# Reordering the first weight-pair work on the Pool and Scalar queues of the Strassen-style FFN up-projection

A Trainium2 kernel in raw Bass, reviewed for correctness before it was run.

## The reference

~~~python
import math
import jax, jax.numpy as jnp
from jax import lax
import numpy as np
D_MODEL = 1024
BATCH = 1
SEQ = 1024
DEPTH = 1
D_MIX = 2 * D_MODEL
D_CONV = D_MIX // 2
D_LRU = D_MIX - D_CONV
CONV_GROUPS = 8
LRU_HEADS = 8
LRU_HEAD_DIM = D_LRU // LRU_HEADS
CONV_KERNEL = 31
SHORT_CONV = 4
LRU_C = 8.0
D_IN = 3 * D_CONV + 2 * D_LRU
EPS = 1e-6
def rmsnorm(x, g):
    xf = x.astype(jnp.float32)
    y = xf * lax.rsqrt(jnp.mean(xf * xf, axis=-1, keepdims=True) + EPS)
    return (y * g.astype(jnp.float32)).astype(x.dtype)
def layernorm(x, g, b):
    xf = x.astype(jnp.float32)
    mu = jnp.mean(xf, axis=-1, keepdims=True)
    var = jnp.mean(jnp.square(xf - mu), axis=-1, keepdims=True)
    y = (xf - mu) * lax.rsqrt(var + EPS)
    return (y * g.astype(jnp.float32) + b.astype(jnp.float32)).astype(x.dtype)
def causal_depthwise_conv(v, w, b):
    k, ch = w.shape
    y = lax.conv_general_dilated(
        v, w.astype(v.dtype)[:, None, :], window_strides=(1,),
        padding=[(k - 1, 0)], dimension_numbers=("NWC", "WIO", "NWC"),
        feature_group_count=ch)
    return y + b.astype(v.dtype)
def linear_scan(a, bx):
    def step(h, inp):
        a_t, b_t = inp
        h = a_t * h + b_t
        return h, h
    h0 = jnp.zeros((a.shape[0], a.shape[2]), jnp.float32)
    _, hs = lax.scan(step, h0, (jnp.swapaxes(a, 0, 1), jnp.swapaxes(bx, 0, 1)))
    return jnp.swapaxes(hs, 0, 1)
def first_inputs(seed: int = 0) -> dict:
    key = jax.random.key(seed)
    ks = jax.random.split(key, 24)
    f32 = jnp.float32
    nrm = lambda k, s, sc: (jax.random.normal(k, s, f32) * sc)
    x = jax.random.normal(ks[0], (BATCH, SEQ, D_MODEL), f32)
    c = jax.random.normal(ks[1], (BATCH, D_MODEL), f32)
    norm_g = 1.0 + nrm(ks[2], (DEPTH, D_MODEL), 0.05)
    mod_w = nrm(ks[3], (DEPTH, D_MODEL, 3 * D_MODEL), 0.5 * D_MODEL ** -0.5)
    mod_b = nrm(ks[4], (DEPTH, 3 * D_MODEL), 0.02)
    w_in = nrm(ks[5], (DEPTH, D_MODEL, D_IN), D_MODEL ** -0.5)
    dw_w = nrm(ks[6], (DEPTH, CONV_KERNEL, D_CONV), CONV_KERNEL ** -0.5)
    dw_b = nrm(ks[7], (DEPTH, D_CONV), 0.02)
    cln_g = 1.0 + nrm(ks[8], (DEPTH, D_CONV), 0.05)
    cln_b = nrm(ks[9], (DEPTH, D_CONV), 0.02)
    pw2_w = nrm(ks[10], (DEPTH, D_CONV, D_CONV), D_CONV ** -0.5)
    pw2_b = nrm(ks[11], (DEPTH, D_CONV), 0.02)
    sc_w = nrm(ks[12], (DEPTH, SHORT_CONV, D_LRU), SHORT_CONV ** -0.5)
    sc_b = nrm(ks[13], (DEPTH, D_LRU), 0.02)
    wr = nrm(ks[14], (DEPTH, LRU_HEADS, LRU_HEAD_DIM, LRU_HEAD_DIM), LRU_HEAD_DIM ** -0.5)
    br = nrm(ks[15], (DEPTH, D_LRU), 0.02)
    wi = nrm(ks[16], (DEPTH, LRU_HEADS, LRU_HEAD_DIM, LRU_HEAD_DIM), LRU_HEAD_DIM ** -0.5)
    bi = nrm(ks[17], (DEPTH, D_LRU), 0.02)
    a0 = jax.random.uniform(ks[18], (DEPTH, D_LRU), f32, 0.9, 0.999)
    s = a0 ** (1.0 / LRU_C)
    lam = jnp.log(s) - jnp.log1p(-s)
    w_out = nrm(ks[19], (DEPTH, D_MIX, D_MODEL), D_MIX ** -0.5)
    final_g = 1.0 + nrm(ks[20], (D_MODEL,), 0.05)
    return {"x": x, "c": c, "norm_g": norm_g, "mod_w": mod_w, "mod_b": mod_b,
            "w_in": w_in, "dw_w": dw_w, "dw_b": dw_b, "cln_g": cln_g, "cln_b": cln_b,
            "pw2_w": pw2_w, "pw2_b": pw2_b, "sc_w": sc_w, "sc_b": sc_b,
            "wr": wr, "br": br, "wi": wi, "bi": bi, "lam": lam,
            "w_out": w_out, "final_g": final_g}
def first_block(x, c, norm_g, mod_w, mod_b, w_in, dw_w, dw_b, cln_g, cln_b,
              pw2_w, pw2_b, sc_w, sc_b, wr, br, wi, bi, lam, w_out, final_g):
    bsz, seq, _ = x.shape
    c_act = jax.nn.silu(c)
    for l in range(DEPTH):
        mod = c_act @ mod_w[l] + mod_b[l]
        shift, scale, gate = jnp.split(mod, 3, axis=-1)
        h = rmsnorm(x, norm_g[l]) * (1.0 + scale[:, None, :]) + shift[:, None, :]
        u = h @ w_in[l]
        cv, cg, cs, lx, ls = jnp.split(
            u, [D_CONV, 2 * D_CONV, 3 * D_CONV, 3 * D_CONV + D_LRU], axis=-1)
        v = cv * jax.nn.sigmoid(cg)
        v = causal_depthwise_conv(v, dw_w[l], dw_b[l])
        v = jax.nn.silu(layernorm(v, cln_g[l], cln_b[l]))
        v = v @ pw2_w[l] + pw2_b[l]
        y_conv = v * jax.nn.silu(cs)
        xs = causal_depthwise_conv(lx, sc_w[l], sc_b[l])
        xh = xs.reshape(bsz, seq, LRU_HEADS, LRU_HEAD_DIM)
        r = jax.nn.sigmoid(jnp.einsum("bshd,hde->bshe", xh, wr[l]).reshape(bsz, seq, D_LRU) + br[l])
        i = jax.nn.sigmoid(jnp.einsum("bshd,hde->bshe", xh, wi[l]).reshape(bsz, seq, D_LRU) + bi[l])
        log_a = (-LRU_C * r.astype(jnp.float32)
                 * jax.nn.softplus(-lam[l].astype(jnp.float32)))
        a = jnp.exp(log_a)
        mult = jnp.sqrt(-jnp.expm1(2.0 * log_a))
        bx = mult * (i * xs).astype(jnp.float32)
        hs = linear_scan(a, bx).astype(x.dtype)
        y_lru = hs * jax.nn.silu(ls)
        y = jnp.concatenate([y_conv, y_lru], axis=-1) @ w_out[l]
        x = x + (1.0 + gate[:, None, :]) * y
    return rmsnorm(x, final_g)
GRID_W = 64
CTX_LEN = 256
N_MIXERS = 2
M_HEADS = 4
M_DV = D_MODEL // M_HEADS
M_DK = M_DV // 2
M_CHUNK = 128
M_PROJ = 2 * M_HEADS * M_DK + 2 * M_HEADS * M_DV + 4 * M_HEADS
F_GROUPS = 8
F_GROUP_DIM = D_MODEL // F_GROUPS
FFN_DIM = 2816
CONV_W = 3
def rmsnorm_2(x, g):
    x32 = x.astype(jnp.float32)
    y = x32 * lax.rsqrt(jnp.mean(x32 * x32, axis=-1, keepdims=True) + EPS)
    return (y * g.astype(jnp.float32)).astype(x.dtype)
def modulate(h, shift, scale):
    return h * (1 + scale[..., None, :]) + shift[..., None, :]
def _ctx_stream_needed(layer):
    return any(j % N_MIXERS == 0 for j in range(layer + 1, DEPTH))
def mlstm_project(h, w_in, b_in):
    B, T, _ = h.shape
    hk, hv = M_HEADS * M_DK, M_HEADS * M_DV
    p = h @ w_in + b_in
    q, k, v, o, gates = jnp.split(p, [hk, 2 * hk, 2 * hk + hv, 2 * hk + 2 * hv], axis=-1)
    def heads(t, d):
        return t.reshape(B, T, M_HEADS, d).transpose(0, 2, 1, 3).astype(jnp.float32)
    q = heads(q, M_DK)
    k = heads(k, M_DK) * (M_DK ** -0.5)
    v = heads(v, M_DV)
    g = gates.astype(jnp.float32).reshape(B, T, 4, M_HEADS).transpose(2, 0, 3, 1)
    fwd = (g[0], jax.nn.log_sigmoid(g[1]))
    bwd = (g[2], jax.nn.log_sigmoid(g[3]))
    return q, k, v, o, fwd, bwd
def mlstm_zero_state(B):
    return (jnp.zeros((B, M_HEADS, M_DK, M_DV), jnp.float32),
            jnp.zeros((B, M_HEADS, M_DK), jnp.float32),
            jnp.zeros((B, M_HEADS), jnp.float32))
def mlstm_chunk_scan(q, k, v, logi, logf, state0, with_outputs):
    B, H, T, _ = q.shape
    L = M_CHUNK
    nc = T // L
    def chunks(t):
        return jnp.moveaxis(t.reshape((B, H, nc, L) + t.shape[3:]), 2, 0)
    tri = jnp.tril(jnp.ones((L, L), dtype=bool))
    def step(carry, inp):
        C, n, m = carry
        qc, kc, vc, li, lf = inp
        b = jnp.cumsum(lf, axis=-1)
        bL = b[..., -1]
        g_s = bL[..., None] - b + li
        m_new = jnp.maximum(bL + m, jnp.max(g_s, axis=-1))
        a = jnp.exp(bL + m - m_new)
        ws = jnp.exp(g_s - m_new[..., None])
        C_new = a[..., None, None] * C + jnp.einsum('bhs,bhsd,bhse->bhde', ws, kc, vc)
        n_new = a[..., None] * n + jnp.einsum('bhs,bhsd->bhd', ws, kc)
        if not with_outputs:
            return (C_new, n_new, m_new), None
        dmat = jnp.where(tri, b[..., :, None] - b[..., None, :] + li[..., None, :], -jnp.inf)
        inter = b + m[..., None]
        m_t = jnp.maximum(inter, jnp.max(dmat, axis=-1))
        w_inter = jnp.exp(inter - m_t)
        s = jnp.einsum('bhtd,bhsd->bhts', qc, kc) * jnp.exp(dmat - m_t[..., None])
        num = w_inter[..., None] * jnp.einsum('bhtd,bhde->bhte', qc, C) + jnp.einsum('bhts,bhse->bhte', s, vc)
        den = w_inter * jnp.einsum('bhtd,bhd->bht', qc, n) + jnp.sum(s, axis=-1)
        h = num / jnp.maximum(jnp.abs(den), jnp.exp(-m_t))[..., None]
        return (C_new, n_new, m_new), h
    state, hs = lax.scan(step, state0, (chunks(q), chunks(k), chunks(v), chunks(logi), chunks(logf)))
    if with_outputs:
        hs = jnp.moveaxis(hs, 0, 2).reshape(B, H, T, M_DV)
    return hs, state
def mlstm_direction(q, k, v, gates, state0, reverse, with_outputs):
    logi, logf = gates
    if reverse:
        q, k, v = q[:, :, ::-1], k[:, :, ::-1], v[:, :, ::-1]
        logi, logf = logi[..., ::-1], logf[..., ::-1]
    h, state = mlstm_chunk_scan(q, k, v, logi, logf, state0, with_outputs)
    if reverse and with_outputs:
        h = h[:, :, ::-1]
    return h, state
def mlstm_readout(h, o, norm_g, w_out):
    B, H, T, _ = h.shape
    hn = h * lax.rsqrt(jnp.mean(h * h, axis=-1, keepdims=True) + EPS)
    hn = hn * norm_g.astype(jnp.float32).reshape(H, 1, M_DV)
    hn = hn.transpose(0, 2, 1, 3).reshape(B, T, H * M_DV)
    y = (hn * jax.nn.sigmoid(o.astype(jnp.float32))).astype(o.dtype)
    return y @ w_out
def mlstm_mixer(hx, hc, w_in, b_in, norm_g, w_out, ctx_outputs):
    B = hx.shape[0]
    s0 = mlstm_zero_state(B)
    qc, kc, vc, oc, gfc, gbc = mlstm_project(hc, w_in, b_in)
    hcf, st_f = mlstm_direction(qc, kc, vc, gfc, s0, False, ctx_outputs)
    hcb, st_b = mlstm_direction(qc, kc, vc, gbc, s0, True, ctx_outputs)
    qx, kx, vx, ox, gfx, gbx = mlstm_project(hx, w_in, b_in)
    hxf, _ = mlstm_direction(qx, kx, vx, gfx, st_f, False, True)
    hxb, _ = mlstm_direction(qx, kx, vx, gbx, st_b, True, True)
    yx = mlstm_readout(hxf + hxb, ox, norm_g, w_out)
    yc = mlstm_readout(hcf + hcb, oc, norm_g, w_out) if ctx_outputs else None
    return yx, yc
def fourier_mixer(h, w_out, b_out):
    B, T, D = h.shape
    hg = h.astype(jnp.float32).reshape(B, T, F_GROUPS, F_GROUP_DIM)
    y = jnp.real(jnp.fft.fft2(hg, axes=(1, 3), norm="ortho")).reshape(B, T, D).astype(h.dtype)
    return y @ w_out + b_out
def dwconv3(g, w, b, axis):
    n = g.shape[axis]
    pad = [(0, 0)] * g.ndim
    pad[axis] = (1, 1)
    gp = jnp.pad(g, pad)
    return (lax.slice_in_dim(gp, 0, n, axis=axis) * w[0]
            + lax.slice_in_dim(gp, 1, n + 1, axis=axis) * w[1]
            + lax.slice_in_dim(gp, 2, n + 2, axis=axis) * w[2] + b)
def conv_ffn(h, up_w, conv_w, conv_b, down_w, on_grid):
    u, g = jnp.split(h @ up_w, 2, axis=-1)
    if on_grid:
        B, T, F = g.shape
        rows = T // GRID_W
        g = dwconv3(g.reshape(B, rows, GRID_W, F), conv_w, conv_b, axis=2).reshape(B, T, F)
    else:
        g = dwconv3(g, conv_w, conv_b, axis=1)
    return (jax.nn.silu(g) * u) @ down_w
def second_inputs(seed: int = 0) -> dict:
    key = jax.random.key(seed)
    ks = jax.random.split(key, 24)
    D, F = D_MODEL, FFN_DIM
    NA = (DEPTH + N_MIXERS - 1) // N_MIXERS
    NB = DEPTH // N_MIXERS
    nrm = jax.random.normal
    x = nrm(ks[0], (BATCH, SEQ, D), jnp.float32)
    c = nrm(ks[1], (BATCH, D), jnp.float32)
    ctx = nrm(ks[2], (BATCH, CTX_LEN, D), jnp.float32)
    c_ctx = nrm(ks[3], (D,), jnp.float32)
    ada_w = nrm(ks[4], (DEPTH, D, 6 * D), jnp.float32) * D ** -0.5
    ada_b = 0.02 * nrm(ks[5], (DEPTH, 6 * D), jnp.float32)
    pre_mix_g = 1.0 + 0.05 * nrm(ks[6], (DEPTH, D), jnp.float32)
    post_mix_g = 1.0 + 0.05 * nrm(ks[7], (DEPTH, D), jnp.float32)
    pre_ffn_g = 1.0 + 0.05 * nrm(ks[8], (DEPTH, D), jnp.float32)
    post_ffn_g = 1.0 + 0.05 * nrm(ks[9], (DEPTH, D), jnp.float32)
    ffn_up_w = nrm(ks[10], (DEPTH, D, 2 * F), jnp.float32) * D ** -0.5
    ffn_conv_w = nrm(ks[11], (DEPTH, CONV_W, F), jnp.float32) * CONV_W ** -0.5
    ffn_conv_b = 0.02 * nrm(ks[12], (DEPTH, F), jnp.float32)
    ffn_down_w = nrm(ks[13], (DEPTH, F, D), jnp.float32) * F ** -0.5
    m_in_w = nrm(ks[14], (NA, D, M_PROJ), jnp.float32) * D ** -0.5
    lin_b = 0.02 * nrm(ks[15], (NA, M_PROJ - 4 * M_HEADS), jnp.float32)
    f_base = jnp.linspace(3.0, 6.0, M_HEADS, dtype=jnp.float32)
    gn = 0.1 * nrm(ks[16], (NA, 4, M_HEADS), jnp.float32)
    gate_b = gn + jnp.stack([jnp.zeros_like(f_base), f_base, jnp.zeros_like(f_base), f_base])[None]
    m_in_b = jnp.concatenate([lin_b, gate_b.reshape(NA, 4 * M_HEADS)], axis=-1)
    m_norm_g = 1.0 + 0.05 * nrm(ks[17], (NA, M_HEADS * M_DV), jnp.float32)
    m_out_w = nrm(ks[18], (NA, M_HEADS * M_DV, D), jnp.float32) * (M_HEADS * M_DV) ** -0.5
    f_out_w = nrm(ks[19], (NB, D, D), jnp.float32) * D ** -0.5
    f_out_b = 0.02 * nrm(ks[20], (NB, D), jnp.float32)
    return {"x": x, "c": c, "ctx": ctx, "c_ctx": c_ctx,
            "ada_w": ada_w, "ada_b": ada_b,
            "pre_mix_g": pre_mix_g, "post_mix_g": post_mix_g,
            "pre_ffn_g": pre_ffn_g, "post_ffn_g": post_ffn_g,
            "ffn_up_w": ffn_up_w, "ffn_conv_w": ffn_conv_w, "ffn_conv_b": ffn_conv_b,
            "ffn_down_w": ffn_down_w,
            "m_in_w": m_in_w, "m_in_b": m_in_b, "m_norm_g": m_norm_g, "m_out_w": m_out_w,
            "f_out_w": f_out_w, "f_out_b": f_out_b}
def second_block(x, c, ctx, c_ctx, ada_w, ada_b, pre_mix_g, post_mix_g, pre_ffn_g, post_ffn_g,
              ffn_up_w, ffn_conv_w, ffn_conv_b, ffn_down_w,
              m_in_w, m_in_b, m_norm_g, m_out_w, f_out_w, f_out_b):
    cx = jax.nn.silu(c)
    cc = jax.nn.silu(c_ctx)
    h_ctx = ctx
    for i in range(DEPTH):
        is_mlstm = (i % N_MIXERS) == 0
        j = i // N_MIXERS
        ctx_out = _ctx_stream_needed(i)
        sh1, sc1, g1, sh2, sc2, g2 = jnp.split(cx @ ada_w[i] + ada_b[i], 6, axis=-1)
        if is_mlstm or ctx_out:
            csh1, csc1, cg1, csh2, csc2, cg2 = jnp.split(cc @ ada_w[i] + ada_b[i], 6, axis=-1)
        hx = modulate(rmsnorm_2(x, pre_mix_g[i]), sh1, sc1)
        if is_mlstm:
            hc = modulate(rmsnorm_2(h_ctx, pre_mix_g[i]), csh1, csc1)
            yx, yc = mlstm_mixer(hx, hc, m_in_w[j], m_in_b[j], m_norm_g[j], m_out_w[j], ctx_out)
        else:
            yx = fourier_mixer(hx, f_out_w[j], f_out_b[j])
            if ctx_out:
                hc = modulate(rmsnorm_2(h_ctx, pre_mix_g[i]), csh1, csc1)
                yc = fourier_mixer(hc, f_out_w[j], f_out_b[j])
        x = x + g1[..., None, :] * rmsnorm_2(yx, post_mix_g[i])
        if ctx_out:
            h_ctx = h_ctx + cg1[..., None, :] * rmsnorm_2(yc, post_mix_g[i])
        hx = modulate(rmsnorm_2(x, pre_ffn_g[i]), sh2, sc2)
        yx = conv_ffn(hx, ffn_up_w[i], ffn_conv_w[i], ffn_conv_b[i], ffn_down_w[i], True)
        x = x + g2[..., None, :] * rmsnorm_2(yx, post_ffn_g[i])
        if ctx_out:
            hc = modulate(rmsnorm_2(h_ctx, pre_ffn_g[i]), csh2, csc2)
            yc = conv_ffn(hc, ffn_up_w[i], ffn_conv_w[i], ffn_conv_b[i], ffn_down_w[i], False)
            h_ctx = h_ctx + cg2[..., None, :] * rmsnorm_2(yc, post_ffn_g[i])
    return x
def setup_inputs(seed=0):
    out = dict(first_inputs(seed))
    for name, value in second_inputs(seed + 1).items():
        if name != "x":
            out[name + "_2"] = value
    return out
def reference(
    x, c, norm_g, mod_w, mod_b, w_in, dw_w, dw_b, cln_g, cln_b, pw2_w, pw2_b, sc_w, sc_b, wr,
    br, wi, bi, lam, w_out, final_g, c_2, ctx_2, c_ctx_2, ada_w_2, ada_b_2, pre_mix_g_2,
    post_mix_g_2, pre_ffn_g_2, post_ffn_g_2, ffn_up_w_2, ffn_conv_w_2, ffn_conv_b_2,
    ffn_down_w_2, m_in_w_2, m_in_b_2, m_norm_g_2, m_out_w_2, f_out_w_2, f_out_b_2,
):
    x = first_block(
        x, c, norm_g, mod_w, mod_b, w_in, dw_w, dw_b, cln_g, cln_b, pw2_w, pw2_b, sc_w, sc_b,
        wr, br, wi, bi, lam, w_out, final_g,
    )
    return second_block(
        x, c_2, ctx_2, c_ctx_2, ada_w_2, ada_b_2, pre_mix_g_2, post_mix_g_2, pre_ffn_g_2,
        post_ffn_g_2, ffn_up_w_2, ffn_conv_w_2, ffn_conv_b_2, ffn_down_w_2, m_in_w_2, m_in_b_2,
        m_norm_g_2, m_out_w_2, f_out_w_2, f_out_b_2,
    )
_drawn_inputs = setup_inputs
def setup_inputs(seed=0):
    import zlib
    import numpy as np
    out = dict(_drawn_inputs(seed))
    spreads = {}
    factors = {'dw_b': 3.961,
     'cln_b': 6.651,
     'pw2_b': 3.675,
     'br': 8.0,
     'bi': 5.924,
     'ffn_conv_b_2': 7.823}
    for name, (base, spread) in spreads.items():
        noise = np.random.default_rng([zlib.crc32(name.encode()), seed]).standard_normal(out[name].shape)
        drawn = base * np.exp(spread * noise) if base else spread * noise
        out[name] = __import__('jax').numpy.asarray(drawn.astype(out[name].dtype))
    for name, factor in factors.items():
        out[name] = (out[name] * factor).astype(out[name].dtype)
    return out
~~~

## The kernel before

This version passed the check below.

Parts that the change does not touch are left out, as marked.

~~~python
from contextlib import ExitStack
import concourse.bass as bass
from concourse import mybir
F32 = mybir.dt.float32
F32R = mybir.dt.float32r
ALU = mybir.AluOpType
ACT = mybir.ActivationFunctionType
ds = bass.ds
P = 128
EPS = 1e-6
BIG = 1e30
GRID = 64
def block_pair_kernel(nc, A, out):
    x, ctx = A["x"][0], A["ctx_2"][0]
    SEQ, D = x.shape
    CTX = ctx.shape[0]
    KD = D // P
    NT = SEQ // P
    NC = CTX // P
    TAPS = A["dw_w"].shape[1]
    SHORT = A["sc_w"].shape[1]
    FFN = A["ffn_down_w_2"].shape[1]
    KF = FFN // P
    HEADS, DK, DV = 4, P, D // 4
    ALL = CTX + SEQ
    NCH = ALL // P
    HQ = HEADS * DK
    MP = A["m_in_w_2"].shape[2]
    GATE_ROW = MP - 4 * HEADS
    LRU_C = 8.0
    SIDE = 5
    LOG1P_TERMS = 9
    VW = DV + 1
# ... lines 34 to 36 left out
    def dram(name, shape):
        return nc.dram_tensor(name, shape, F32).ap()
# ... lines 39 to 74 left out
    NST = (fill[0] + P - 1) // P
    with ExitStack() as ctxs:
        def sb(name, shape, dt=F32):
            return ctxs.enter_context(nc.sbuf_tensor(name, shape, dt))
        def sem(name):
            return ctxs.enter_context(nc.semaphore(name))
# ... lines 81 to 110 left out
        BEGIN_AT_ONE = ("cs_free0", "cs_free1", "res_free0", "res_free1", "msum_ok", "xs_ok",
# ... lines 112 to 116 left out
        with nc.sbuf_tensor("mod_tiles", [P, 2 * KD, SEQ], F32) as mod_t:
            pass
        XH = sb("XH", [P, KD, SEQ], F32R)
        XL = sb("XL", [P, KD, SEQ], F32R)
        with nc.sbuf_tensor("ctx_memory", [P, 4 * SEQ], F32) as ctx_mem:
            pass
        XCH = sb("XCH", [P, KD, CTX], F32R)
        XCL = sb("XCL", [P, KD, CTX], F32R)
# ... lines 125 to 128 left out
        with nc.sbuf_tensor("combined_tokens", [P, 4, KD // 2, SEQ // 2], F32R) as CT:
            pass
        B2 = sb("B2", [P, KD, SEQ])
        VP = SEQ + 32
        LP = SEQ + 4
        SCR = sb("SCR", [P, VP + LP + 5 * SEQ])
        PV = sb("PV", [P, NST * P])
        NJ = TAPS + SHORT + 6
        PJ = sb("PJ", [P, KD, NJ])
# ... lines 138 to 140 left out
        CA = sb("CA", [P, KD, 4])
        MOD = sb("MOD", [P, 3 * KD])
        ADA = sb("ADA", [P, 6 * KD, 2])
        SC = sb("SC", [P, 9, KD])
# ... lines 145 to 153 left out
        BD = sb("BD", [P, KD // 2])
        US = sb("US", [P, SEQ // 2])
        rec_t = [sb(f"rec{d}", [P, HEADS]) for d in range(2)]
        PS = [ctxs.enter_context(nc.psum_tensor(f"PS{b}", [P, SEQ], F32)) for b in range(4)]
        lxpad = SCR[:, VP:VP + LP]
        T = [SCR[:, 0:SEQ], SCR[:, VP:VP + SEQ]] + [SCR[:, VP + LP + SEQ * n:VP + LP + SEQ * (n + 1)] for n in range(5)]
        LS = T[0][:, 0:5 * 2 * HEADS * ALL // P].rearrange("p (q w) -> p q w", q=5)
# ... lines 161 to 165 left out
        EARLY, LATE = 2, 4
# ... lines 167 to 177 left out
        MOD_PS = PS[2][:, SEQ // 2:SEQ // 2 + 3 * KD]
        LATE_PS = PS[2][:, SEQ // 2:SEQ // 2 + LATE * KD]
# ... lines 180 to 183 left out
        HALF = SEQ // 2
        ORDER = sorted(range(NT), key=lambda c: (max(c, NT - 1 - c), -c))
# ... lines 186 to 191 left out
        H = [strips(mod_t[:, 0:KD, :], n) for n in range(4)] + [halves(ctx_mem[:, SEQ * n:SEQ * (n + 1)]) for n in range(4)]
        H_GATE = [strips(mod_t[:, KD:2 * KD, :], n) for n in range(4)] + [strips(B1, n) for n in range(4)]
        H_PS = (1, 1, 1, 2, 2, 3, 2, 3)
# ... lines 195 to 226 left out
        SUMS = 7
# ... lines 228 to 230 left out
        def channel(p):
            return PAIRS + p if p < 2 else p - 2
        def pcol(name, k=0):
            return PV[:, ds(k + col[name], 1)]
        def pvec(name, n):
            return PV[:, col[name]:col[name] + n]
        RF, RI, RB, RM, RZ, RO = (b2[0:36, ALL * n:ALL * (n + 1)] for n in range(6))
        UN = [b1[0:36, ALL * n:ALL * (n + 1)] for n in range(2, 6)] + [RB]
        stage = [b1[:, ALL * n:ALL * (n + 1)] for n in range(2)]
        RQ = [RI, RF, RO, RZ, RM]
        M = []
# ... lines 242 to 260 left out
        NCOL = 3 * 2 * HEADS
        COLS = b1[:, end:end + NCH * NCOL].rearrange("p (c n) -> p c n", n=NCOL)
        ECOL = b2[:, end:end + NCH * 4 * HEADS].rearrange("p (c n) -> p c n", n=4 * HEADS)
        ROWS = ctx_mem[0:NCOL, 0:ALL]
# ... lines 265 to 280 left out
        STEPS = TAPS - SIDE + 1
        AHEAD = 100
        SHARE = [17] * (KD - 2) + [13, (KD - 1) * STEPS + TAPS + 1 - AHEAD - 17 * (KD - 2) - 13]
        CONV_AT = [AHEAD + sum(SHARE[:i]) for i in range(KD + 1)]
        DVE_HIGH = 3
# ... lines 286 to 301 left out
        CX = Product(HQ // P)
        GxG, Gx = Product(1), Product(GATE_ROW // P)
        Q_TILES, KV_TILES = HQ // P, (HQ + D) // P
        PAIR = GxG.T % 2
        STORES = [(1 + Gx.n - n + 1) // 2 for n in range(2)]
        G5 = Product(2 * KD)
        G6 = Product(4, units=8, tiles=2)
        PAIRS, HK = KF - 2, KD // 2
        LAST_Q = 7 * PAIRS
        down = [(k, min(KD, KF - k)) for k in range(0, KF, KD)]
        G7 = [Product(KD * (1 + (k + kc == KF))) for k, kc in down]
        LAST, LAST_KC, OUT_T = len(down) - 1, down[-1][1], (T[2], T[4])
        LAST_UNIT = Product.unit
# ... lines 315 to 334 left out
        def recurrence(eng, prepare, heads, readout=None):
            def pair(k, at4, seq, seq_next, more=True):
# ... lines 337 to 339 left out
                heads(k, at4 // 2, at4 % 2, seq)
            assert NC == 2 and NT % 2 == 0
            prepare(0, 0, 0, False)
            for u in range(4):
                pair(0, u, False, u == 3)
            for y in range(2 * NT):
                pair(1 + y // 4, y % 4, True, True, y < 2 * NT - 1)
                if readout and y >= NT:
                    readout(y - NT)
        def is_final(x):
            return isinstance(x, int) and x >= 2 * NCH - 2
        def place_of(j, d):
            return ORDER.index(j if d == 0 else NT - 1 - j)
# ... lines 353 to 357 left out
        def _(sp):
# ... lines 359 to 446 left out
            def proj_unit(t, s):
                unit(GxG.U + t, (GxG.U + s) % 2, cols_of(m_in_w, 0, KD, MP - P if isinstance(t, int) and t == 0 else t * P + -P))
            def proj_store(t, s, ctx=False):
                sp.wait_ge(*at("proj_sb", t + 1))
# ... lines 451 to 467 left out
            W = ALL // 16
# ... lines 469 to 511 left out
            V_END = Q_TILES + KV_TILES
# ... lines 513 to 568 left out
            def raw_free(s, v):
                if s == 0:
                    sp.wait_ge(lo_done, G6.U + 9 + v)
                else:
                    sp.wait_ge(*at("q_lo", 7 * s - 5 + v))
                    sp.wait_ge(*at("s_ok", 4 * s))
            for s in range(PAIRS):
                for v in range(2):
                    raw_free(s, v)
# ... lines 578 to 580 left out
            for s in range(2):
                raw_free(PAIRS, s)
                unit(G7[0].U + s, (G7[0].U + s) % 2, cols_of(down_w, 0, KD, s * P))
            def act_load(n):
# ... lines 585 to 591 left out
            for g, (k0, kc) in enumerate(down):
# ... lines 593 to 595 left out
                else:
                    for t in range(2, KD):
                        if t == 5 and g == 0:
                            for h in range(2):
                                sp.dma_start(B2[:, :, HALF * h:HALF * (h + 1)], x3_d.rearrange("(k p) t -> p k t", p=P)[:, :, HALF * h:HALF * (h + 1)]).then_inc(ev("x3_in"), 16)
# ... lines 601 to 615 left out
        def _(pool):
# ... lines 617 to 708 left out
            nc.gpsimd.memset(T[4], 0.0).then_inc(ev("ssq_ok"), 1)
            nc.gpsimd.memset(T[6], 0.0).then_inc(ev("ssq_ok"), 1)
            low_tiles(G3)
            low_tiles(CX)
            low_tiles(GxG)
            low_tiles(Gx)
            def q2(j, d, slot):
                m = M[d]["slots"][slot]
                pool.wait_ge(*at("w_ok", 2 * j + (2 * NC + d + 1)))
                pool.wait_ge(*at("dc_ps", HEADS * 2 * j + HEADS * (2 * NC + d - 1)))
                tt(M[d]["q2"], m["q"], m["U"], ALU.mult).then_inc(ev("q2_ok"), 1)
            low(G5.U + 1, (G5.U + 1) % 2)
            with pool.Fori(0, NT // 2) as i:
                for u in range(2):
                    for d in range(2):
                        q2(2 * i + u, d, u)
            for n in range(4):
                pool.wait_ge(*at("xh_r", n + 1))
                tt(columns(XL, n), by_block(H[n]), columns(XH, n).bitcast(F32), ALU.subtract).then_inc(ev("xl_r"), 1)
            pool.wait_ge(*at("hrms", 4))
            nc.gpsimd.memset(ysum_t, 0.0).then_inc(ev("yssq_ok"), 1)
            def y_sum(t):
                pool.wait_ge(*at("ysq_ok", t + 1))
                pool.wait_ge(*at("yssq_ok", t + 1))
                s = part(ysum_t, t // KD)
                tt(s, s, part(ysq_t, t // KD), ALU.add).then_inc(ev("yssq_ok"), 1)
            def half_low(t):
                low(G5.U + t, (G5.U + t) % 2)
            for t in range(2 * KD - 1):
                half_low(t + 2)
                y_sum(t)
            half_low(2 * KD + 1)
            def first_low(u):
                low(G6.U + u, (G6.U + u) % 2)
            for u in range(2, 6):
                first_low(u)
            def tok(k, h):
                return part(B1[:, k, :], h)
            def down_low(k):
                pool.wait_ge(*at("xh_G7", k + 1))
                tt(XL[:, k, :], act_tile(k), XH[:, k, :].bitcast(F32), ALU.subtract).then_inc(ev("xl_G7"), 1)
            def q_low(q):
                pool.wait_ge(*at("q_hi", q + 1))
                tt(ring(wl, q), weights_of(q % 7), ring(wh, q).bitcast(F32), ALU.subtract).then_inc(ev("q_lo"), 1)
            def weight_sum(s, n):
                if n == 0:
                    for v in range(2):
                        pool.wait_ge(*at(f"q_in{v}", 16 * (s + 1)))
                else:
                    pool.wait_ge(*at("s_ok", 4 * s + (n if n < 3 else 0)))
                if s:
                    pool.wait_ge(*at("q_lo", 7 * s - 3 + n))
                a11, a12, a22 = (weights_of(i) for i in range(3))
                a21 = raw[(G6.U + 1) % 2][:, 0:HK, :]
                x, y, op = ((a21, a22, ALU.add), (sum_of(0), a11, ALU.subtract), (a12, sum_of(1), ALU.subtract), (a11, a21, ALU.subtract))[n]
                tt(sum_of(n), x, y, op).then_inc(ev("s_ok"), 1)
            pool.wait_ge(*at("xl_G6", KD))
            for k in range(HK):
                pool.wait_ge(*at("h2_t1", k + 1))
                tt(tok(k, 0), tok(k, 1), tok(k, 0), ALU.subtract).then_inc(ev("t1_add"), 1)
            first_low(6)
            first_low(7)
            for k in range(HK):
                pool.wait_ge(*at("t23_add", 2 * k + 2))
                tt(tok(k + HK, 0), tok(k + HK, 0), tok(k + HK, 1), ALU.subtract).then_inc(ev("t4_add"), 1)
            for q in range(LAST_Q):
                q_low(q)
                s, i = divmod(q, 7)
                if 1 <= q <= 4:
                    weight_sum(0, q - 1)
                if i in (5, 6) and s < PAIRS - 1:
                    for n in range(2 * i - 10, 2 * i - 8):
                        weight_sum(s + 1, n)
            down_low(0)
            down_low(1)
            low(G7[0].U, G7[0].U % 2)
            down_low(2)
            down_low(3)
            for g in range(len(down)):
                last = g == len(down) - 1
                if not last:
                    low_tiles(G7[g])
                else:
                    nc.gpsimd.memset(T[0], 0.0).then_inc(ev("zssq_ok"), 1)
                    low(G7[g].U + 1, (G7[g].U + 1) % 2, LAST_KC)
                    for t in range(2 * KD - 1):
                        if t < 2 * KD - 2:
                            low(G7[g].U + 2 + t, (G7[g].U + t) % 2, LAST_KC)
                        pool.wait_ge(*at("zsq_ok", t + 1))
                        pool.wait_ge(*at("zssq_ok", t + 1))
                        s = part(T[0], t // KD)
                        tt(s, s, part(T[3], t // KD), ALU.add).then_inc(ev("zssq_ok"), 1)
        @block.scalar
        def _(act):
            step = Chain(act, "act_step")
            f = nc.scalar.activation
            def high(U, slot, kc=KD):
                act.wait_ge(landed[slot], U // 2 * 16 + 16)
                act.wait_ge(unit_used, U + 1)
                f(wh[slot][:, 0:kc, :], raw[slot][:, 0:kc, :], ACT.Copy).then_inc(hi_done, 1)
            def high_at(base, i, kc=KD):
                act.wait_ge(landed[base % 2], 16 * i + 16 * (base // 2 + 1))
                act.wait_ge(unit_used, 2 * i + (base + 1))
                f(wh[base % 2][:, 0:kc, :], raw[base % 2][:, 0:kc, :], ACT.Copy).then_inc(hi_done, 1)
            def second(g, kc=KD):
                high_at(g.U + 1, 0, kc)
            def tiles(g, evac, opened=True, kc=KD, kc_next=KD):
                def pair(i, first, kcs):
                    for s in range(2):
                        if not first:
                            high_at(g.U + 1 + s, i, kcs[s])
                        elif s == 0:
                            high_at(g.U + 2, i, kcs[s])
                        if evac:
                            act.wait_ge(unit_used, 2 * i + (g.U + s + 3))
                            evac(2 * i + s, PS[(g.T + s) % 2], taken[(g.T + s) % 2])
                pair(0, opened, (kc, kc))
                if g.n // 2 > 2:
                    with act.Fori(1, g.n // 2 - 1) as i:
                        pair(i, False, (kc, kc))
                pair(g.n // 2 - 1, False, (kc, kc_next))
            for c in range(NT // 2):
                act.dma_start(B1[:, 2 * c:2 * c + 2, :], x[2 * P * c:2 * P * (c + 1), :].rearrange("(c p) d -> p c d", p=P)).then_inc(ev(f"x_in{c}"), 16)
            act.dma_start(ctx_t, ctx.rearrange("(c p) d -> p c d", p=P)).then_inc(ev("ctx_tok"), 16)
            act.wait_ge(*at("consts", 3))
            for c in range(NT + NC):
                if c < NT:
                    act.wait_ge(*at(f"x_in{c // 2}", 16))
                else:
                    act.wait_ge(*at("ctx_tok", 16))
                step.link(f(PS[3][:], B1[:, c, :] if c < NT else ctx_t[:, c - NT, :], ACT.Square, accum_out=small[:, 0, c:c + 1]))
            f(small[:, 1, 0:NT + NC], small[:, 0, 0:NT + NC], ACT.Sqrt, scale=1.0 / D, bias=eps[:]).then_inc(ev("rms"), 1)
            act.wait_ge(*at("pv", 1))
            for n, name in enumerate(("c", "c", "c_2", "c_ctx")):
                f(CA[:, :, n], pvec(name, KD), ACT.Silu).then_inc(ev("ca"), 1)
            step.link(f(lam4[:, 0, :], pvec("lam", KD), ACT.Abs))
            f(lam4[:, 1, :], lam4[:, 0, :], ACT.Exp, scale=-1.0).then_inc(ev("lam_e"), 1)
            act.wait_ge(*at("diag", 1))
            for c in range(NC):
                step.sig(f(ctx_t[:, c, :], ctx_t[:, c, :], ACT.Copy, scale=small[:, 2, NT + c:NT + c + 1]))
            step.wait()
# ... lines 850 to 1030 left out
            def x1_squares(i, s0=0, s1=2):
                for s in range(s0, s1):
                    if not (isinstance(i, int) and i == 0 and s == 0):
                        high_at(G3.U + 1 + s, i)
                    t = 2 * i + s
                    if isinstance(i, int) and t == KD - 1:
                        high_at(CX.U + 1, 0)
                    act.wait_ge(*at("x1_ok", t + 1))
# ... lines 1039 to 1078 left out
            def proj_pairs(first, n, ctx=False, fn=ACT.Identity):
                with act.Fori(0, n // 2) as i:
                    step.loop(i, 2 if fn == ACT.Identity and not ctx else 4)
                    for u in range(2):
                        high_at(GxG.U + first + u + 1, i)
# ... lines 1084 to 1168 left out
            def x_square(h, k):
                act.wait_ge(*at(f"x3_sb{h}", k + 1))
                if h == 1 and k == 0:
                    act.wait_ge(*at("n3_ps0", 1))
                    act.wait_ge(*at("xl_G6", KD))
# ... lines 1174 to 1221 left out
            for k in range(KD):
                h2_high(1, k)
            def q_high(q):
                s, i = divmod(q, 7)
                if i < 3:
# ... lines 1227 to 1234 left out
            def tok_high(i, k):
                t = {2: part(B1[:, k + HK, :], 0), 3: part(B1[:, k, :], 0), 4: part(B1[:, k + HK, :], 1), 6: part(B1[:, k, :], 1)}[i]
                if i == 2:
                    act.wait_ge(*at("t4_add", k + 1))
                elif i != 3:
                    act.wait_ge(*at("t23_add", 2 * k + (2 if i == 4 else 1)))
                dst = tokens_of(i)[0][:, k, :]
                if i in (2, 3):
                    ins = f(dst, t, ACT.Copy)
                else:
                    ins = f(dst, t, ACT.Identity, bias=ADA[:, 3 * KD + HK + k, 0:1] if i == 4 else BD[:, k:k + 1])
                ins.then_inc(ev("xt_hi"), 1)
            def first_gate(p):
                b, c = (2 if p else G6.T % 2), channel(p)
                act.wait_ge(unit_used, 2 * p + (G6.U + 7))
                act.wait_ge(*at("ffn_conv", p))
                act.wait_ge(*at("ffn_silu", p))
                f(T[0], PS[b][:], ACT.Copy).then_inc(ev("g_sb"), 1)
                f(T[1], PS[b][:], ACT.Identity, scale=pcol("ffn_conv_w", c + KF), bias=pcol("ffn_conv_b_2", c)).then_inc(ev("g_sb"), 1)
                act.wait_ge(*at("g_sb", 2 * p + 2))
                if b < 2:
                    act.sem_inc(taken[b], 1)
            def first_silu(p):
                act.wait_ge(*at("ffn_conv", p + 1))
                act.wait_ge(*at("act_sb", p))
                f(T[3], T[1], ACT.Silu).then_inc(ev("ffn_silu"), 1)
            def gate_centre(s, h):
                act.wait_ge(*at("sum_ok", SUMS * s + 1 + 3 * h))
                if s == 0:
                    act.wait_ge(*at("ffn_silu", 2))
                f(part(T[1], h), part(T[0], h), ACT.Identity, scale=pcol("ffn_conv_w", s + KF), bias=pcol("ffn_conv_b_2", s)).then_inc(ev("gc_ok"), 1)
            def pair_copy(s):
                act.wait_ge(*at("q_used", 7 * s + 1))
                if s:
                    act.wait_ge(*at("sum_ok", SUMS * s))
                f(US[:], bank_of(7 * s), ACT.Copy).then_inc(ev("pair_copy"), 1)
            def act_store(s):
                act.wait_ge(*at("act_sb", s + 3))
                act.dma_start(act_d[P * s:P * (s + 1), :], T[2]).then_inc(ev("act_out"), 16)
            def gate_silu(s):
                act.wait_ge(*at("cv_ok", 2 * s + 2))
                act.wait_ge(*at("act_sb", s + 2))
                f(T[3], T[1], ACT.Silu).then_inc(ev("ffn_silu"), 1)
            def down_high(g, first, end):
                for k in range(first, end):
                    n = down[g][0] + k
                    if n < KD:
                        act.wait_ge(*at("act_sb", n + 3))
                    else:
                        act.wait_ge(*at(f"act_in{n % 4}", 16 * (n // 4 - KD // 4 + 1)))
                    if g == 0:
                        act.wait_ge(*at("q_used", LAST_Q - 3 if k < HK else LAST_Q - 1))
                    else:
                        x_used(G7[g - 1], f"x_used_G7{g - 1}", k)
                    f(XH[:, k, :], act_tile(n), ACT.Copy).then_inc(ev("xh_G7"), 1)
            act.wait_ge(*at("x3_out", 32))
            act.wait_ge(*at("bd_ok", 1))
            high_at(G6.U + 6, 0)
            first_gate(0)
            high_at(G6.U + 7, 0)
            for i in (4, 6):
                for k in range(HK):
                    tok_high(i, k)
            q_high(0)
            q_high(1)
            first_silu(0)
            for k in range(HK):
                tok_high(2, k)
            first_gate(1)
            q_high(2)
            for k in range(HK):
                tok_high(3, k)
            q_high(3)
            for s in range(PAIRS):
                last = s == PAIRS - 1
                q_high(7 * s + 4)
                pair_copy(s)
                q_high(7 * s + 5)
                if s == 0:
                    first_silu(1)
                gate_centre(s, 0)
                q_high(7 * s + 6)
                if s > KD:
                    act_store(s - 1)
                if not last:
                    for i in range(3):
                        q_high(7 * (s + 1) + i)
                    gate_centre(s, 1)
                    q_high(7 * (s + 1) + 3)
                    gate_silu(s)
                else:
                    down_high(0, 0, 2)
                    act.wait_ge(*at("q_used", LAST_Q - 2))
                    high_at(G7[0].U, 0)
                    down_high(0, 2, HK)
                    gate_centre(s, 1)
                    down_high(0, HK, KD)
                    gate_silu(s)
                    act_store(s)
            def fin_copy(n):
                act.wait_ge(*at("out_ps", n + 1))
                if n >= 2:
                    act.wait_ge(*at(f"fin_out{n % 2}", 16 * (n // 2)))
                f(OUT_T[n % 2], PS[2 + n % 2 if n < 4 else n % 2][:], ACT.Copy).then_inc(ev("fin_sb"), 1)
            for g, (k0, kc) in enumerate(down):
                if g:
                    down_high(g, 0, kc)
                if g == 0:
                    act.wait_ge(*at("q_used", LAST_Q))
                second(G7[g], kc)
                if g < len(down) - 1:
                    tiles(G7[g], None, True, kc, down[g + 1][1])
                else:
                    for t in range(2 * KD):
                        if t < 2 * KD - 2:
                            high_at(G7[g].U + 2 + t, 0, kc)
                        act.wait_ge(*at("z_ok", g * KD + t + 1))
                        act.wait_ge(*at("zssq_ok", t + 1))
                        f(part(T[3], t // KD), part(B1[:, t % KD, :], t // KD), ACT.Square).then_inc(ev("zsq_ok"), 1)
                        if t == KD:
                            half_root("n4", PS[2], part(T[6], 0), 0)
                        elif t in (2 * KD - 3, 2 * KD - 2):
                            for n in range(2):
                                fin_copy(2 * (t - 2 * KD + 3) + n)
            half_root("n4", PS[2], part(T[6], 1), 1)
            for n in range(4, NT):
                fin_copy(n)
        @block.tensor
        def _(pe):
            mm = nc.tensor.matmul
            def product(ps, w, kc, X, n, ready=None, before=0, release=None):
                XHt, XLt = X
                step_n = min(n, 512)
                total, seen = 3 * kc, 0
                for k in range(kc):
                    if ready:
                        pe.wait_ge(*at(ready, before + k + 1))
                    for W, Y in ((wh[w], XHt), (wl[w], XHt), (wh[w], XLt)):
                        for c in range(0, n, step_n):
                            last = mm(ps[:, c:c + step_n], W[:, k, :], Y[:, k, c:c + step_n], start=(seen == 0), stop=(seen == total - 1))
                        seen += 1
                    if release and k < kc - 1:
                        last.then_inc(ev(release), 1)
                return last
            def tile(U, slot, ps, tk, nth, kc=KD, X=(XH, XL), n=SEQ, **kw):
                pe.wait_ge(lo_done, U + 3)
                pe.wait_ge(tk, nth + 1)
                product(ps, slot, kc, X, n, **kw).then_inc(unit_used, 1)
            def opening(g, ready, kc=KD, before=0):
                pe.wait_ge(lo_done, g.U + 4)
                for s in range(2):
                    pe.wait_ge(taken[(g.T + s) % 2], (g.T + s) // 2 + 1)
                for k in range(kc):
                    pe.wait_ge(*at(ready, before + k + 1))
                    for s in range(2):
                        w, ps = (g.U + s) % 2, PS[(g.T + s) % 2]
                        for n, (W, Y) in enumerate(((wh[w], XH), (wl[w], XH), (wh[w], XL))):
                            for c in range(0, SEQ, 512):
                                last = mm(ps[:, c:c + 512], W[:, k, :], Y[:, k, c:c + 512], start=(k == 0 and n == 0), stop=(k == kc - 1 and n == 2))
                        if k == kc - 1:
                            last.then_inc(unit_used, 1)
# ... lines 1396 to 1467 left out
            def gates(i):
                U = gate_unit(i)
# ... lines 1470 to 1497 left out
            def late_chunk_opening(g, ready):
                for s, k0, k1 in ((0, 0, KD - 1), (1, 0, KD - 3), (0, KD - 1, KD), (1, KD - 3, KD)):
# ... lines 1500 to 1503 left out
                    for k in range(k0, k1):
                        pe.wait_ge(*at(ready, k + 1))
                        for n, (W, Y) in enumerate(((wh[w], XH), (wl[w], XH), (wh[w], XL))):
                            for c in range(0, SEQ, 512):
                                last = mm(ps[:, c:c + 512], W[:, k, :], Y[:, k, c:c + 512], start=(k == 0 and n == 0), stop=(k == KD - 1 and n == 2))
                    if k1 == KD:
                        last.then_inc(unit_used, 1)
            late_chunk_opening(G1, "xl_G1")
            for t in range(2, KD):
                if t == 3:
                    pe.wait_ge(*at("msum_ok", KD))
                    pe.wait_ge(*at("r_ok", KD))
                    stat(PS[2], msum_t, event="mean_ps")
                elif t == KD - 2:
                    pe.wait_ge(*at("ln_sum", KD - 1))
                    token_sums(PS[3], T[5], event="var_ps")
                elif t == KD - 1:
                    pe.wait_ge(*at("ln_diag", 1))
                    stat(PS[3], T[6], event="ln_r")
# ... lines 1523 to 1569 left out
            DC = [PS[2][:, 512:512 + VW], PS[0][:, 512:512 + VW]]
            DEN = PS[0][:, SEQ - HEADS:SEQ]
            pe.wait_ge(taken[0], (G5.T + 1) // 2 + 1)
            pe.wait_ge(taken[1], G5.T // 2 + 1)
            def transposes(k, slot, d, seq):
                m = M[d]["slots"][slot]
                n, x, j, y = indices(k, slot, d)
                pe.wait_ge(*at(f"chunk_in{d}{slot}", 32 * k + 32))
                if isinstance(x, int) and x == 0:
                    pe.wait_ge(*at("cols_sb", 1))
                if not is_final(x):
# ... lines 1581 to 1583 left out
                if seq:
                    if not (isinstance(y, int) and y == 0):
                        pe.wait_ge(*at("p_ok", y))
                    for h in range(HEADS):
# ... lines 1588 to 1596 left out
            def heads(k, slot, d, seq):
# ... lines 1598 to 1603 left out
                if seq:
                    pe.wait_ge(*at("p_ok", y + 1))
                    pe.wait_ge(*at("q2_ok", y + 1))
                    pe.wait_ge(*at("c_ok", HEADS * (2 * NCH - 2) if final else HEADS * x))
                    if final and x == 2 * NCH - 1:
                        pe.wait_ge(*at("rec_ok", y))
                    for h in range(HEADS):
# ... lines 1611 to 1614 left out
                for h in range(HEADS):
# ... lines 1616 to 1621 left out
                    if h >= 2:
                        pe.wait_ge(*at("c_ok", HEADS * x + (h - 1)))
                    elif not seq:
                        pe.wait_ge(*at("c_ok", HEADS * x))
                    elif h == 1:
                        pe.wait_ge(*at("rec_ok", y + 1))
                    mm(DC[h % 2], m["kw"][:, h, :], m["va"][:, h, :], start=True, stop=True).then_inc(ev("dc_ps"), 1)
# ... lines 1629 to 1648 left out
            def piece(ps, w, X, k, c, n):
                for m, (W, Y) in enumerate(((wh[w], XH), (wl[w], XH), (wh[w], XL))):
                    last = mm(ps[:, c:c + n], W[:, k, :], Y[:, k, c:c + n], start=(k == 0 and m == 0), stop=(k == KD - 1 and m == 2))
                return last
            def half_tile(g, t, ps, h, between={}):
# ... lines 1654 to 1676 left out
            def square_mean(h, k):
                pe.wait_ge(*at("xsq_ok", KD * h + k + 1))
                if h == 1 and k == 0:
                    pe.wait_ge(*at("h2_t0", KD))
                last = mm(part(PS[3], 1), avg[:], xsq_part(h, k), start=(k == 0), stop=(k == KD - 1))
# ... lines 1682 to 1698 left out
            for t in range(2, 2 * KD):
# ... lines 1700 to 1702 left out
                if t == KD:
                    pe.wait_ge(*at("xl_r", NT))
                elif t == KD + 1:
                    pe.wait_ge(*at("yssq_ok", KD + 1))
                    half_mean(PS[2], part(ysum_t, 0), event="n2_ps0")
# ... lines 1708 to 1726 left out
            def pair_product(s, i):
                q, (W_H, W_L) = 7 * s + i, (ring(wh, 7 * s + i), ring(wl, 7 * s + i))
                X_H, X_L = tokens_of(i)
# ... lines 1730 to 1732 left out
                if q in (0, 2):
                    pe.wait_ge(taken[q // 2], (G6.T + 3 - q // 2) // 2 + 1)
                elif q == 4:
                    pe.wait_ge(*at("g_sb", 4))
                elif q == 6:
                    pe.wait_ge(*at("act_sb", 2))
                elif earlier:
                    pe.wait_ge(*at(*bank_read(earlier[-1])))
                if s == 0 and i in (2, 3, 4, 6):
                    pe.wait_ge(*at("xt_lo", HK * (i - 1 if i < 6 else 4)))
                for k in range(HK):
                    for n, (W, Y) in enumerate(((W_H, X_H), (W_L, X_H), (W_H, X_L))):
                        ins = mm(bank, W[:, k, :], Y[:, k, :], start=(k == 0 and n == 0), stop=(k == HK - 1 and n == 2))
                ins.then_inc(ev("q_used"), 1)
            for s in range(PAIRS):
                for i in range(7):
                    pair_product(s, i)
            pe.wait_ge(*at("sum_ok", SUMS * (PAIRS - 1)))
            for g, (k0, kc) in enumerate(down[:LAST]):
                group(G7[g], "xl_G7", k0, f"x_used_G7{g}", kc)
            def last_piece(t, k):
                h, w, b = t // KD, (G7[LAST].U + t) % 2, (G7[LAST].T + t) % 2
                for m, (W, Y) in enumerate(((wh[w], XH), (wl[w], XH), (wh[w], XL))):
                    c = HALF * h
                    last = mm(PS[b][:, c:c + HALF], W[:, k, :], Y[:, k, c:c + HALF], start=(k == 0 and m == 0), stop=(k == LAST_KC - 1 and m == 2))
                if k == LAST_KC - 1:
                    last.then_inc(unit_used, 1)
# ... lines 1760 to 1763 left out
            def out_transposes(n):
# ... lines 1765 to 1770 left out
                last.then_inc(ev("out_ps"), 1)
            pe.wait_ge(*at("sum_ok", SUMS * PAIRS))
            AHEAD_K = 3
            for k in range(LAST_KC + AHEAD_K):
# ... lines 1775 to 1783 left out
            for t in range(2, 2 * KD):
                if t == KD + 1:
                    pe.wait_ge(*at("zssq_ok", KD + 1))
                    half_mean(PS[2], part(T[0], 0), event="n4_ps0")
                elif t >= KD + 6:
                    for n in range(2):
                        out_transposes(2 * (t - KD - 6) + n)
# ... lines 1791 to 1801 left out
        def _(dve):
            step = Chain(dve, "dve_step")
            V = nc.vector
# ... lines 1805 to 1894 left out
            def conv_steps(first, end):
                for n in range(first, end):
# ... lines 1897 to 1902 left out
                    if back == 0:
                        dve.wait_ge(*at("v_ok", j + 1))
                        step.link(V.tensor_copy(acc[:, 0:1], PJ[:, j, TAPS:TAPS + 1]))
                    elif back == 1 and side:
                        dve.wait_ge(*at("side_sum", (SIDE - 1) * (j + 1)))
                        step.link(V.scalar_tensor_tensor(out=acc[:, 1:SEQ], in0=v[:, 0:SEQ - 1], scalar=tap(1), in1=side_t[j][:, 1:SEQ],
                                                         op0=ALU.mult, op1=ALU.add))
                        dve.sem_inc(ev("side_read"), 1)
                    elif back == 1:
                        step.link(V.tensor_scalar(acc[:, 1:SEQ], v[:, 0:SEQ - 1], tap(1), PJ[:, j, TAPS:TAPS + 1], ALU.mult, ALU.add))
                    elif back < (TAPS - SIDE if side else TAPS):
                        step.link(V.scalar_tensor_tensor(out=acc[:, back:SEQ], in0=v[:, 0:SEQ - back], scalar=tap(back), in1=acc[:, back:SEQ],
                                                         op0=ALU.mult, op1=ALU.add))
# ... lines 1916 to 2155 left out
            DC = [PS[2][:, 512:512 + VW], PS[0][:, 512:512 + VW]]
            DEN = PS[0][:, SEQ - HEADS:SEQ]
# ... lines 2158 to 2173 left out
            def heads(k, slot, d, seq):
                n, x, j, y = indices(k, slot, d)
                if seq:
# ... lines 2177 to 2182 left out
                    V.reciprocal(r, r).then_inc(ev("rec_ok"), 1)
                final, add = is_final(x), seq and j >= NT // 2
                def add_heads(p):
                    q = place_of(j, d)
# ... lines 2187 to 2196 left out
                for h in range(HEADS):
                    if not final:
                        dve.wait_ge(*at("dc_ps", HEADS * x + (h + 1)))
                        C = M[d]["C"][:, h, :]
                        stt(out=C, in0=C, scalar=M[d]["slots"][slot]["U"][:, h, last:last + 1], in1=DC[h % 2],
                            op0=ALU.mult, op1=ALU.add).then_inc(ev("c_ok"), 1)
                    if add and h % 2:
                        add_heads(h // 2)
                if not final:
# ... lines 2206 to 2271 left out
            def tok_low(i, k):
# ... lines 2273 to 2275 left out
                if i in (2, 3):
                    ins = V.tensor_tensor(L_t[:, k, :], tok(k + HK if i == 2 else k, 0), high, ALU.subtract)
                elif i == 4:
                    ins = stt(out=L_t[:, k, :], in0=tok(k + HK, 1), scalar=ADA[:, 3 * KD + HK + k, 0:1], in1=high, op0=ALU.add, op1=ALU.subtract)
                else:
# ... lines 2281 to 2340 left out
            first_act(1)
            for s in range(PAIRS):
                last = s == PAIRS - 1
                bank_sum(s, 0)
                gate_conv(s, 0)
# ... lines 2346 to 2380 left out
            FINAL_AT = {KD + 1: (0, 2), KD + 2: (2, 4), KD + 3: (4, 6), KD + 4: (6, KD)}
# ... lines 2382 to 2393 left out
_INS = ["x", "c", "norm_g", "mod_w", "mod_b", "w_in", "dw_w", "dw_b", "cln_g", "cln_b", "pw2_w", "pw2_b", "sc_w", "sc_b",
# ... lines 2395 to 2397 left out
def kernel(**inputs):
# ... lines 2399 to 2404 left out
    for name in _INS:
        a = _np.ascontiguousarray(inputs[name])
        arrays[f"in_{name}"] = a
        args[name] = nc.dram_tensor(f"in_{name}", a.shape, _mybir.dt.from_np(a.dtype), kind="ExternalInput").ap()
    shape = inputs["x"].shape
    out = nc.dram_tensor("out_dram", shape, _mybir.dt.float32, kind="ExternalOutput").ap()
# ... lines 2411 to 2414 left out
~~~

## The change

The up-projection runs seven half-size products per channel pair. Scalar makes the high part of each weight block, Pool makes the low part, and Pool also forms four weight sums per pair. The change spreads the sums of pair 1 over Pool's steps 6 to 9. On Scalar, the high parts of products 6, 7 and 8 move ahead of pair 0's first gate work, so that the tensor engine is fed earlier. Later pairs keep their order.

~~~diff
--- before.py
+++ after.py
@@ -775,9 +775,11 @@
                 q_low(q)
                 s, i = divmod(q, 7)
                 if 1 <= q <= 4:
                     weight_sum(0, q - 1)
-                if i in (5, 6) and s < PAIRS - 1:
+                elif 6 <= q <= 9:
+                    weight_sum(1, q - 6)
+                elif i in (5, 6) and s < PAIRS - 1:
                     for n in range(2 * i - 10, 2 * i - 8):
                         weight_sum(s + 1, n)
             down_low(0)
             down_low(1)
@@ -1310,15 +1312,19 @@
                 q_high(7 * s + 4)
                 pair_copy(s)
                 q_high(7 * s + 5)
                 if s == 0:
+                    q_high(6)
                     first_silu(1)
+                    q_high(7)
+                    q_high(8)
                 gate_centre(s, 0)
-                q_high(7 * s + 6)
+                if s:
+                    q_high(7 * s + 6)
                 if s > KD:
                     act_store(s - 1)
                 if not last:
-                    for i in range(3):
+                    for i in range(0 if s else 2, 3):
                         q_high(7 * (s + 1) + i)
                     gate_centre(s, 1)
                     q_high(7 * (s + 1) + 3)
                     gate_silu(s)
~~~

## The check

The check is the build for the chip, then a run in the instruction-level simulator with its race detector on. The run must end, and the outputs must be finite and agree with the reference within bounds. The ways it can end:

A. it passes
B. a data race: two accesses to the same memory (SBUF, PSUM or DRAM) that nothing orders, a PSUM bank conflict among them
C. a semaphore race: a wait that different increments can meet, or an increment or clear that is not ordered with a wait and can change what the wait sees
D. deadlock or hang: instructions wait on each other for ever, whether the build finds the cycle, the simulator stops, or the run times out
E. NaN or inf turns up in an output or on the way
F. wrong values: finite, but they differ from the reference by more than the check allows
G. a read of memory that was never written or still holds another tile's data, or an access out of bounds
H. the build refuses the kernel: no space, an operand or instruction that the hardware rules do not allow, or a check of the builder such as low-precision accumulation
I. the chip stops the program with an error

## The review, before the run

**Sizes.** FFN is 2816, so KF = 22, PAIRS = 20 and LAST_Q = 140.

**Scalar order, pair 0.** The sequence is now `q_high` 4, 5, 6, 7, 8, then 9 from `range(0 if s else 2, 3)`, then 10. Each index is issued once. Later pairs keep 7s+4, 5, 6, then the next pair's 0 to 3.

- `q_high(6)` should need the fourth sum of pair 0, which Pool makes at q = 4 after `q_low(4)`. That is safe.
- `q_high(7)` needs pair 1's raw weights. SP loads them at `q_lo` 2 and 3 and `s_ok` 4, all of which come earlier.
- Product 6 waits for `act_sb` 2, which needs `first_silu(1)`. That call stands after `q_high(6)` but does not depend on product 6.
- No cycle was found. The body of `q_high` is left out; its ring appears to hold four half slots.

**Pool order, q by q.** This place deserves the least trust. The branches are `1 <= q <= 4`, `elif 6 <= q <= 9`, and `elif i in (5, 6) and s < PAIRS - 1`.

- q = 1 to 4 makes sums (0,0) to (0,3), and `s_ok` reaches 4.
- q = 5 has s = 0 and i = 5. It misses the first two branches and takes the old third one, so `range(0, 2)` runs `weight_sum(1, 0)` and `weight_sum(1, 1)`. `s_ok` becomes 6.
- q = 6 runs `weight_sum(1, 0)` again (7), and q = 7 runs `weight_sum(1, 1)` again (8).
- q = 8 runs `weight_sum(1, 2)` (9), and q = 9 runs `weight_sum(1, 3)` (10).

Pair 1 therefore makes six increments where every consumer counts four. From here `s_ok` runs two ahead.

**Raw buffers against the pair 2 load.** `raw_free(2, 0)` waits for `q_lo` ≥ 7·2−5 = 9 and `s_ok` ≥ 8. `s_ok` is 8 after the repeated (1,1) at q = 7, and `q_lo` is 9 after `q_low(8)`. Both hold before `weight_sum(1, 2)` reads a12 and before `weight_sum(1, 3)` reads a11. SP may start the DMA over that raw slot while Pool still has to read it.

`raw_free(2, 1)` needs `q_lo` 10, which comes with `q_low(9)`. `weight_sum(1, 3)` reads a21 from that slot afterwards. The guard `at("s_ok", 4 * s)` was the only thing ordering these reads before the load, and it is now met early.

**Sums against Scalar's reads.** By the pattern of counts, `q_high(10)` waits for `s_ok` 5, which the first (1,0) meets. Its ring wait reaches back only to `q_low(6)`, and the repeated write of `sum_of(0)` follows that. Nothing orders the read against the second write. `q_high(12)` would want 7, which the repeated (1,0) gives before `sum_of(2)` is rewritten by (1,2).

**Pool against itself.** The repeated (1,1) waits for `s_ok` 5, not 7, so it does not wait for the second write of `sum_of(0)`. `weight_sum(2, 1)` waits for 9, which (1,2) already gave, so it does not wait for `weight_sum(2, 0)`. The Trainium skill's "GPSIMD Engine Reference" says consecutive Pool instructions are no barrier between cores, and the code itself puts waits here.

**Numerics and other outcomes.** The repeats recompute the same values if the raw slots are intact. A late `weight_sum(1, 3)` could take pair 2's a11 and give finite wrong values, but the race detector should speak first. The extra increments only satisfy waits sooner, so they do not cause a hang. All `s_ok` increments come from Pool in order, so an ambiguous semaphore is less likely than an unordered memory access. No shape, dtype or allocation changes.

Chances: A 5%, B 83%, C 4%, D 3%, E 0.5%, F 3%, G 0.5%, H 1%, I 0%.

Forecast: B

## The result

The version failed with a data race.

~~~text
RaceCondition: Single-core race (core 0)
WRITE(SCR) without proper synchronization with prior op READ(SCR) which is Pool instruction #273, but this WRITE is only synchronized with Pool instructions through #272.
Prior Instruction I-1606 :  PL TensorTensor wait:S[q_lo]>=5 out=[dt.float32@SCR_set+4644:[[7204, 128], [1, 512]]] in=[dt.float32@SCR_set+4132:[[7204, 128], [1, 512]], dt.float32@raw1_set:[[1024, 128], [1, 512]]] op=AluOpType.subtract  update:S[s_ok]++1
Current Instruction I-1612 :  PL TensorTensor wait:S[q_lo]>=4 out=[dt.float32@SCR_set+4132:[[7204, 128], [1, 512]]] in=[dt.float32@raw0_set:[[1024, 128], [1, 512]], dt.float32@raw0_set+512:[[1024, 128], [1, 512]]] op=AluOpType.add  update:S[s_ok]++1
~~~

## The repair

A later version passed the same check. Against the failing version:

~~~diff
--- before.py
+++ after.py
@@ -772,19 +772,19 @@
                 pool.wait_ge(*at("t23_add", 2 * k + 2))
                 tt(tok(k + HK, 0), tok(k + HK, 0), tok(k + HK, 1), ALU.subtract).then_inc(ev("t4_add"), 1)
             for q in range(LAST_Q):
                 q_low(q)
                 s, i = divmod(q, 7)
                 if 1 <= q <= 4:
                     weight_sum(0, q - 1)
                 elif 6 <= q <= 9:
                     weight_sum(1, q - 6)
-                elif i in (5, 6) and s < PAIRS - 1:
+                elif i in (5, 6) and 0 < s < PAIRS - 1:
                     for n in range(2 * i - 10, 2 * i - 8):
                         weight_sum(s + 1, n)
             down_low(0)
             down_low(1)
             low(G7[0].U, G7[0].U % 2)
             down_low(2)
             down_low(3)
             for g in range(len(down)):
                 last = g == len(down) - 1
~~~

## Why

The fault is a duplicated pair of sums. Pool's loop now reads `if 1 <= q <= 4`, `elif 6 <= q <= 9`, `elif i in (5, 6) and s < PAIRS - 1`. The new branch makes all four sums of pair 1 at q = 6 to 9. The old branch made them at q = 5 (i = 5) and q = 6 (i = 6). The new `elif` takes q = 6 away from the old branch but leaves it q = 5. So `range(0, 2)` still runs `weight_sum(1, 0)` and `weight_sum(1, 1)` at q = 5, and both run again at q = 6 and q = 7.

The message fits this by its numbers. SCR is 1056 + 1028 + 5120 = 7204 wide, and T[4] starts at 4132.

- I-1606 subtracts `raw1` from SCR+4132 into SCR+4644 and waits for `q_lo` ≥ 5. That is n = 1: `sum_of(0)` minus a11 into `sum_of(1)`, with 7·1−3+1 = 5. It is `weight_sum(1, 1)` at q = 5.
- I-1612 adds two halves of `raw0` into SCR+4132 and waits for `q_lo` ≥ 4. That is n = 0: a21 + a22 into `sum_of(0)`, with 7·1−3 = 4. It is the second `weight_sum(1, 0)`, at q = 6.

For n = 0 the function waits for the loads and for `q_lo`, but not for `s_ok`. The `q_lo` wait and, through the loads, the wait of `raw_free` for `s_ok` 4·s order the write of `sum_of(0)` after the previous pair's readers on Pool. For pair 1 the `q_lo` wait names the fourth increment, that of `q_low(3)`, and the loads need `s_ok` 4, that of `weight_sum(0, 3)` at q = 4. Both lie after pair 0's reader, `weight_sum(0, 1)` at q = 2, but before the reader at q = 5. The repeated write is therefore unordered with that read.

The last Pool instruction known to be finished is #272. This agrees with the first `weight_sum(1, 0)`, whose increment I-1606's own wait for `s_ok` 5 covers. The read itself is #273.

The repair is one condition, `0 < s < PAIRS - 1`. At q = 5 the last branch is now skipped, and pair 1 is made once, at q = 6 to 9. Pairs 2 to 19 still come from s = 1 to 18. The increments of `s_ok` fall from 82 to 80, four for each of the 20 pairs.

The existing waits then fit again. `weight_sum(1, 0)` at q = 6 waits for `q_low(3)`, after pair 0's reader at q = 2. `weight_sum(2, 0)` waits for 11, the increment of `q_low(10)`, after pair 1's reader at q = 7. This cures the cause: it removes the extra write and adds no wait to quiet the detector.

The Scalar hunk has nothing to do with the fault, because the repaired version keeps it unchanged and passes. The change from `if` to `elif` is harmless for q = 1 to 4, where i is never 5 or 6.

The run stopped at this first race. The two extra increments also leave `s_ok` two ahead, so `raw_free(2, 0)`, waiting for 8, could be met before `weight_sum(1, 3)` reads a11. That this would have given a second race or wrong values was not run. The mapping of loads to raw slots and the body of `q_high` stand in lines left out.

## On a chip

The reported pair alone may well do no harm: both instructions are elementwise over the same 128 partitions, and the Trainium skill's "GPSIMD Engine Reference" has each core finish its own share before starting the next, with the stale-read danger lying in partitions another core wrote. The surplus `s_ok` increments could do harm, by letting a weight load overwrite a raw buffer that Pool has yet to read. That rests on `raw_free` and the counts in the code and was not run.

## The review in hindsight

The review was right in letter and cause. The deciding step was walking Pool's loop q by q through the three branches: "q = 5 has s = 0 and i = 5. It misses the first two branches and takes the old third one". That gave the doubled sums and the surplus of two in `s_ok`.

It did not name the pair that the detector met first. Under "Pool against itself" it looked at the repeated `weight_sum(1, 1)` reading `sum_of(0)`, one step later than the repeated write by `weight_sum(1, 0)` against the first reader. The branch `if n == 0:` takes no `s_ok` wait, and 7·1−3 = 4 names `q_low(3)`, which precedes q = 5; the loads it waits for need no more than `s_ok` 4, met at q = 4. Those lines would have shown it.

It also leaned on the skill's statement that consecutive Pool instructions are no barrier between cores, without adding that the sums here do not cross cores. The danger described there concerns partitions written by a different core, while these sums stay within each core's own partitions. The statement supports the chip risk less than the review implied.

## What to carry to other kernels

When a special case is put in front of a general branch, list the index values of both by hand and check that each piece of work is still issued exactly once; here one of two old trips stayed behind. A wait written as a fixed count covers what came before that count, so work issued a second time can pass on the old count and be left unordered with what the first issue did. Count the total increments of each semaphore against what its waiters assume per round.
